# A change to a kernel

A Trainium2 kernel in Tile. Each change is traced through the code before it is run; then its result is given, and at the end why.

## The inputs

From the reference program:

~~~python
D_MODEL = 1024
BATCH = 1
SEQ = 512
DEPTH = 2
GRID_W = 64
CTX_LEN = 256
N_BRANCH = 4
BRANCH_W = 512
HY_CH = 512
HY_ORDER = 2
HY_BANDS = 16
HY_EMB = 1 + 2 * HY_BANDS
HY_FFN = 64
HY_MIN_DECAY = 3.07
HY_MAX_DECAY = 15.35
GA_HEADS = 4
GA_KV = 2
GA_HD = 128
ML_HEADS = 4
ML_HD = 128
ML_CHUNK = 64
ML_GATES = 2 * 2 * ML_HEADS
WA_HEADS = 8
WA_KV = 2
WA_HD = 64
WINDOW = 128
Q_BLOCK = 128
ROPE_BASE = 10000.0
D_FF = 4 * D_MODEL
EPS = 1e-6
NEG_INF = -1e30
HY_COLS = 3 * HY_CH
GA_COLS = (GA_HEADS + 2 * GA_KV) * GA_HD
ML_COLS = 4 * ML_HEADS * ML_HD + ML_GATES
WA_COLS = (WA_HEADS + 2 * WA_KV) * WA_HD
GATE_COLS = N_BRANCH * D_MODEL
N_IN = HY_COLS + GA_COLS + ML_COLS + WA_COLS + GATE_COLS
kernel_name = "hybrid_parallel_gated_diffusion_block"
_first_inputs = setup_inputs
_narrow_inputs = setup_inputs
~~~

The reference program's inputs, by name, type and shape:

~~~text
x: float32 [1, 512, 1024]
c: float32 [1, 1024]
ctx: float32 [1, 256, 1024]
c_ctx: float32 [1024]
w_mod: float32 [2, 1024, 6144]
b_mod: float32 [2, 6144]
ln1_g: float32 [2, 1024]
ln2_g: float32 [2, 1024]
w_in: float32 [2, 1024, 9488]
hy_conv_w: float32 [2, 3, 1536]
hy_conv_b: float32 [2, 1536]
hy_pe_w1: float32 [2, 33, 64]
hy_pe_b1: float32 [2, 64]
hy_freq: float32 [2, 2, 64]
hy_pe_w2: float32 [2, 64, 64]
hy_pe_b2: float32 [2, 64]
hy_pe_w3: float32 [2, 64, 2048]
hy_decay: float32 [2, 2048]
hy_skip: float32 [2, 2, 512]
ga_q_g: float32 [2, 128]
ga_k_g: float32 [2, 128]
ml_conv_w: float32 [2, 3, 1024]
ml_conv_b: float32 [2, 1024]
ml_gate_b: float32 [2, 16]
ml_norm_g: float32 [2, 512]
wa_sink: float32 [2, 8]
w_up: float32 [2, 4, 512, 1024]
w_out: float32 [2, 1024, 1024]
mlp_w1: float32 [2, 1024, 4096]
mlp_b1: float32 [2, 4096]
mlp_w2: float32 [2, 4096, 1024]
mlp_b2: float32 [2, 1024]
final_g: float32 [1024]
~~~

## The kernel

This version passes the check below. Parts that the changes do not touch are left out, as marked.

~~~python
import itertools
import math
from collections import deque
from contextlib import ExitStack
import numpy as np
import concourse.bass as bass
import concourse.tile as tile
from concourse import mybir
from concourse._compat import with_exitstack
F32 = mybir.dt.float32
F32R = mybir.dt.float32r
I32 = mybir.dt.int32
AF = mybir.ActivationFunctionType
ALU = mybir.AluOpType
AX = mybir.AxisListType
PSUM = bass.MemoryType.PSUM
DRAM = bass.MemoryType.DRAM
P = 128
D = 1024
KD = D // P
SEQ = 512
CTX = 256
TOT = SEQ + CTX
DEPTH = 2
EPS = 1e-6
NEG = -1e30
HY0, GA0, ML0, WA0, GT0 = 0, 1536, 2560, 4624, 5392
LAT = (0, SEQ)
CTXS = (SEQ, CTX)
# ... lines 30 to 38 stand in the diff
        self.lab, self.body, self.pre, self.kind, self.end, self.after = lab, body, pre, kind, end, after
        self.loaded = False
VROWS = [
    ("b_mod", 48), ("ln1_g", 8), ("ln2_g", 8), ("hy_conv_w", 36), ("hy_conv_b", 12), ("hy_skip", 8),
# ... lines 43 to 45 left out
def host_constants():
# ... lines 47 to 51 left out
    pos = np.arange(SEQ)
    row, col = (pos // 64).astype(f4), (pos % 64).astype(f4)
    for nm, hd in (("ga", 128), ("wa", 64)):
# ... lines 55 to 66 left out
        tt = np.arange(n // 2)
# ... lines 68 to 71 left out
        b0 = np.arange(n // 2)
# ... lines 73 to 87 left out
def hybrid_block(ctx: ExitStack, tc: tile.TileContext, I, C, out, dbg=None, stop=None):
    nc = tc.nc
    dbg = dbg or {}
    cp = ctx.enter_context(tc.tile_pool(name="const", bufs=1))
    hp = ctx.enter_context(tc.tile_pool(name="hpool", bufs=1))
    rp = ctx.enter_context(tc.tile_pool(name="raw", bufs=4))
    wp = ctx.enter_context(tc.tile_pool(name="wsplit", bufs=6))
    sp = ctx.enter_context(tc.tile_pool(name="slots", bufs=1))
    tp = ctx.enter_context(tc.tile_pool(name="tiny", bufs=18))
    pp = ctx.enter_context(tc.tile_pool(name="psum", bufs=1, space=PSUM))
    dp = ctx.enter_context(tc.tile_pool(name="scratch", bufs=1, space=DRAM))
    cnt, ph, clk, last, busy = [0], ["pre"], [0.0], [None], [False]
    def uid(s):
        cnt[0] += 1
        return f"{ph[0]}__{s}_{cnt[0]}"
    def slot(dt=F32, name="s"):
        return sp.tile([P, TOT], dt, tag="t", name=uid(name), bufs=NT)
    def big(dt=F32, name="s"):
        return sp.tile([P, 1024], dt, tag="s", name=uid(name), bufs=NS)
    def tiny(w, name="t"):
        return tp.tile([P, w], F32, tag=f"t{w}", name=uid(name))
    def p2():
        return pp.tile([P, 1024], F32, tag="p2", name=uid("p2"), bufs=2)
    def p1():
        return pp.tile([P, 512], F32, tag="p1", name=uid("p1"), bufs=2)
# ... lines 113 to 120 left out
    def acc_tile(segs, filler=False):
        if filler:
            return [(t0, n, pf1()[:, :n]) for t0, n in segs]
        w, t = span(segs), p2()
        return [(w.start, w.stop - w.start, t[:, w])]
    def dram(shape, name):
        return dp.tile(shape, F32, tag=name, name=name)
    def dump(name, ap, dst=None):
        if name in dbg:
            nc.sync.dma_start(dbg[name] if dst is None else dst(dbg[name]), ap)
    def const(name, shape, src=None, dt=F32, eng=None):
        t = cp.tile(shape, dt, tag=name, name=name)
        if src is not None:
            (eng or nc.sync).dma_start(t, src)
        return t
    def ts(o, i, a, b, op0, op1=None, eng=None):
        if op1 is None:
            (eng or nc.vector).tensor_scalar(o, i, a, None, op0)
        else:
            (eng or nc.vector).tensor_scalar(o, i, a, b, op0, op1)
    def tt(o, a, b, op, eng=None):
        (eng or nc.vector).tensor_tensor(o, a, b, op)
    def stt(o, a, s, b, op0, op1):
        nc.vector.scalar_tensor_tensor(o, a, s, b, op0, op1)
    def act(o, i, f, bias=0.0, scale=1.0, accum=None):
        if accum is None:
            nc.scalar.activation(o, i, f, bias=bias, scale=scale)
        else:
            nc.scalar.activation(o, i, f, bias=bias, scale=scale, accum_out=accum)
    def low(H, L, src, heng=None, leng=None):
# ... lines 151 to 154 left out
        tt(L, src, H.bitcast(F32), ALU.subtract, eng=leng)
    def after(ins, prev):
        if prev is not None:
            tc.add_manual_dep(ins.ins, prev.ins.name, mybir.DependencyInfo(
# ... lines 159 to 163 left out
    def mm(ps, a, b, start, stop_, pos=None):
        n = int(np.prod(ps.shape[1:]))
        if a.dtype == F32R:
            cost = n * (0.43e-3 if n >= 256 else 1.7e-3)
        else:
            cost = max(n * 1.7e-3, 0.214)
        if pos is None:
            in_order(nc.tensor.matmul(ps, lhsT=a, rhs=b, start=start, stop=stop_), cost)
        else:
            in_order(nc.tensor.matmul(ps, lhsT=a, rhs=b, start=start, stop=stop_, tile_position=pos),
                     cost * ps.shape[0] / P)
    def mm3(ps, a, b, start, stop_):
        mm(ps, a[0], b[0], start, False)
        mm(ps, a[0], b[1], False, False)
        mm(ps, a[1], b[0], False, stop_)
    def tr(o, i):
        n = i.partition_size() if hasattr(i, "partition_size") else i.shape[0]
        in_order(nc.tensor.transpose(o, i, ident[:n, :n]), 0.109)
    ident = const("ident", [P, P], C["ident"], eng=nc.scalar)
    mask_r = const("mask_r", [P, 3 * P], dt=F32R)
    ident_r = const("ident_r", [P, P], dt=F32R)
# ... lines 185 to 188 left out
    inv_d = const("inv_d", [P, 1])
# ... lines 190 to 198 left out
    vbase, r0 = {}, 0
    for nm, cnt_ in VROWS:
        vbase[nm] = r0
# ... lines 202 to 205 left out
        vt = cp.tile([P, 256], F32, tag=f"vec{l}", name=f"vec{l}")
# ... lines 207 to 227 left out
        def turn(early):
            ps = p1()
            if early:
                tr(ps[:, 0:EARLY], raw[0][0:EARLY, :P])
                nc.vector.tensor_copy(vt[:, 0:EARLY], ps[:, 0:EARLY])
                return
            for j in range(2):
                tr(ps[:, j * P : (j + 1) * P], raw[j][:, :P])
            nc.vector.tensor_copy(vt[:, EARLY:256], ps[:, EARLY:256])
        return vt, loads, turn
    def vcol(vt, nm, i=0):
        b = vbase[nm] + i
        return vt[:, b : b + 1]
    def rawtile():
        return rp.tile([P, 512], F32, tag="raw", name=uid("raw"))
# ... lines 243 to 245 left out
    def load(src):
        raw = rawtile().rearrange("p (k n) -> p k n", k=4)
        if callable(src):
            src(raw)
        else:
            newest[0] = nc.sync.dma_start(raw, src.rearrange("(k p) n -> p k n", p=P))
        H, L = whalf()
        low(H, L, raw, leng=nc.gpsimd)
# ... lines 254 to 271 stand in the diff
            clk[0] += lat or 0.0
    def span(segs):
        a = min(s[0] for s in segs)
# ... lines 275 to 289 stand in the diff
    cc = slot(name="cc")
    nc.sync.dma_start(cc[0:8, :P], I["c"].rearrange("a (k p) -> (a k) p", p=P))
    nc.sync.dma_start(cc[8:16, :P], I["c_ctx"].rearrange("(k p) -> k p", p=P))
    scp = const("scp", [P, KD, 32])
    nc.gpsimd.memset(scp, 0.0)
# ... lines 295 to 303 left out
    modT = [const(f"modT{l}", [P, 48, 2]) for l in range(DEPTH)]
# ... lines 305 to 312 left out
    def mod_block(l, vt, j):
        S = {}
        def pre(b, x):
            def f():
                S[b, x] = rawtile().rearrange("p (k n) -> p k n", k=4)
                c0 = j * 512 + b * P
                nc.sync.dma_start(S[b, x], I["w_mod"][l][512 * x : 512 * x + 512, c0 : c0 + P].rearrange("(k p) n -> p k n", p=P))
            return f
        def body(b, x):
# ... lines 322 to 332 left out
        def finish():
            mod_finish(l, vt, j, S["ev"])
            return
            yield
        lab = f"mod{l}"
        us = [Unit(lab, body(b, x), pre(b, x), "r", end=x == 1) for b in range(4) for x in range(2)]
# ... lines 339 to 372 stand in the diff
        def turn(e, ins):
            after(ins, tail.get(e))
# ... lines 375 to 382 stand in the diff
                for k in ks:
                    T[k] = slot(name="nt")
                def first(k):
# ... lines 386 to 392 stand in the diff
                        turn("A", A.activation(t, t, AF.Identity, bias=col(sh, k), scale=col(sc, k)))
                        turn("A", A.copy(H, t))
                        turn("P", G.tensor_tensor(L, t, H.bitcast(F32), ALU.subtract))
                    else:
# ... lines 397 to 403 stand in the diff
                second(4 * x)
                first(4 * x + 2)
                second(4 * x + 1)
                second(4 * x + 2)
                second(4 * x + 3)
        yield WT["nm"]
    def conv3(u, ps, w0, w1, w2, b):
        cuts = []
        for t0, n, ap in ps:
            cuts += [(t0, n, ap)] if n <= 512 else [(t0, 512, ap[:, :512]), (t0 + 512, n - 512, ap[:, 512:])]
        for t0, n, ap in cuts:
# ... lines 415 to 419 left out
    def sine(o, src, b, fr, n):
        a, r = fslot(name="sa"), fslot(name="sr")
        A, R = a[0:64, :n], r[0:64, :n]
# ... lines 423 to 430 left out
        return nc.scalar.activation(o, A, AF.Sin, bias=0.0, scale=1.0)
    def filter_hidden(l, n, eng):
# ... lines 433 to 435 left out
        eng.dma_start(mw[0:64, 64:128], I["hy_pe_w2"][l])
        cols = tiny(8, "fcol")
        for j, src in enumerate((I["hy_pe_b1"][l], I["hy_pe_b2"][l], I["hy_freq"][l, 0], I["hy_freq"][l, 1])):
            eng.dma_start(cols[0:64, j : j + 1], src.rearrange("(p o) -> p o", o=1))
        yield 5.0
        ps = pf1()
# ... lines 442 to 448 stand in the diff
        sine(h2[0:64, :n], ps[0:64, :n], cols[0:64, 1:2], cols[0:64, 3:4], n)
        sines[l, n] = nc.scalar.copy(h2s[0:64, :n], h2[0:64, :n])
        tt(h2s[64:128, :n], h2[0:64, :n], h2s[0:64, :n].bitcast(F32), ALU.subtract)
        hidden[l, n] = h2s
        yield 8.0
    hidden, sines, begun = {}, {}, set()
# ... lines 455 to 457 left out
        for nm in ("fc", "fs"):
# ... lines 459 to 476 left out
    def filter_spectrum(l, n, inputs):
        kt, nb = n // P, n // 256
        h2, sd = hidden[l, n], spec[l, n]
        tabs, rs, parts, fetch, ahead = inputs
        for i, (o, hf) in enumerate(parts):
# ... lines 482 to 512 left out
            for ri in range(2):
                for b in range(nb):
# ... lines 515 to 520 left out
                    od, kk = fslot(name="od"), fslot(name="kk")
# ... lines 522 to 530 left out
            pc = pf1()
            for c in range(2):
                mm(pc[:, c : c + 1], acc[:, c * P : (c + 1) * P], ones, True, True)
            r0 = o * 4 + hf * 2
            rsqrt_cols(rs[:, r0 : r0 + 2], pc[:, 0:2], 2)
            yield WT["sp4"]
    def filters(l, ns):
        for n in ns:
# ... lines 539 to 545 stand in the diff
            inputs = spectrum_inputs(l, n)
            yield 9.0
            yield from wait
# ... lines 549 to 555 stand in the diff
        while busy[0]:
# ... lines 557 to 571 stand in the diff
    def tokens_major(v, segs):
        dst = p2()
        for t0, n in segs:
# ... lines 575 to 581 stand in the diff
        nc.sync.dma_start(cos, C["wa_cos"])
        nc.sync.dma_start(sin, C["wa_sin"])
        sink = sinks[l]
        def rope(ps, sg):
# ... lines 586 to 599 left out
        half = lambda r: slice(64 * r, 64 * r + 64)
# ... lines 601 to 608 left out
        def stack_k(s):
            HH, L = [slot(F32R, "wkH") for _ in range(2)], slot(F32R, "wkL")
# ... lines 611 to 616 left out
        full = [LAT, CTXS]
        nblk = 6 if CTXS in segs else 4
        K, Q, Y, PY = {}, {}, {}, {}
        def query(j):
            def perm(raw, x):
                for r in range(2):
                    c0 = WA0 + (j + 4 * r) * 64
                    nc.sync.dma_start(raw[:, :, r * 64 : r * 64 + 64],
                                      wcols(I["w_in"][l][:, c0 : c0 + 64], x).rearrange("(k p) n -> p k n", p=P))
            def use(ps):
                Q[j] = rope(ps, segs)
            return 0, segs, perm, use
# ... lines 629 to 635 stand in the diff
        V = slot(name="wV")
        done = nc.vector.tensor_copy(V[:, :TOT], pt[:, :TOT])
        if l == 0:
            after(nc.vector.tensor_copy(mask_r, mask_w), done)
        kHH, kL = stack_k(rope2(*K[0], full))
        yield WT["waq"]
        Q[0] = stack_q(rope2(*Q[0], segs), segs)
# ... lines 643 to 647 left out
        def step(j, i, r):
                    X = Q[j][r]
                    tp_ = slice(0, P)
                    h = j + 4 * r
                    rr = slice(64 * r, 64 * r + 64)
                    tq = slice(i * P, (i + 1) * P)
                    if i < 4:
                        k0, k1 = max(0, (i - 1) * P), min(SEQ, (i + 2) * P)
# ... lines 656 to 692 stand in the diff
                    px = p2()
                    for b in range(o // P):
                        tr(px[:, b * P : (b + 1) * P], pr[:, b * P : (b + 1) * P])
# ... lines 696 to 719 left out
    def global_branch(l, vt, mov, segs, ymk):
        w = span(segs)
        full = [LAT, CTXS]
# ... lines 723 to 725 left out
        def take(ps, nm, lat=True):
# ... lines 727 to 759 left out
        K, Q, Y = {}, {}, {}
# ... lines 761 to 768 left out
        def query(h):
            def use(ps):
                Q[h] = take(ps, "ga_q_g")
            return GA0 + h * P, segs, None, use
# ... lines 773 to 827 left out
    def mlstm_branch(l, vt, mov, segs, ymk):
        w = span(segs)
        full = [LAT, CTXS]
# ... lines 831 to 835 left out
        W = []
# ... lines 837 to 862 left out
        b0 = vbase["ml_norm_g"]
# ... lines 864 to 867 left out
            def use(nm, f):
                def g(ps):
                    T[nm] = f(ps)
                return g
# ... lines 872 to 887 left out
        def columns():
# ... lines 889 to 902 left out
            B, A, M = slot(name="mB"), slot(name="mA"), slot(name="mM")
# ... lines 904 to 925 left out
            R = big(name="mR")
# ... lines 927 to 1157 left out
        done = set()
# ... lines 1159 to 1199 left out
    def gate_units(l, n, m, mov, segs, put, after=0.0):
        W, T = {}, {}
        src = I["w_in"][l][:, GT0 + n * D + m * P : GT0 + n * D + (m + 1) * P]
        def pre(x):
            def f():
                W[x] = load(wcols(src, x))
# ... lines 1206 to 1208 left out
                T["ps"] = acc_tile(segs, True)
# ... lines 1210 to 1213 left out
    def pipe(gens, depth=2):
# ... lines 1215 to 1233 left out
    jobs, side, mods = deque(), deque(), deque()
    cur = [None, 0.0, None]
    def prefetch():
        for q, kind in ((jobs, "w"), (mods, "r")):
            n = 1 if cur[0] is not None and cur[0].kind == kind else 0
            for u in itertools.islice(q, 6):
                if u.pre is None:
                    continue
                if n >= 2 or not u.loaded and u.after > clk[0] + 1e-6:
                    break
# ... lines 1244 to 1250 stand in the diff
            return [cur[2]] if cur[2] else []
        return [q for q in (side, mods, jobs) if q]
    def next_fill():
# ... lines 1254 to 1265 stand in the diff
            cur[2] = None if cur[0].end else q
            prefetch()
        if cur[1] > t:
            ph[0] = mine
# ... lines 1270 to 1277 left out
    def run(lab, gen, pace=0):
        ready, i = clk[0], 0
# ... lines 1280 to 1293 left out
    def drain():
        while cur[0] is not None or jobs or side or mods:
            if not fill_step():
                clk[0] = max(next_fill(), clk[0] + 0.05)
# ... lines 1298 to 1306 left out
        u.body = one(u)
        side.append(u)
    def up_weights(l, n, m):
        src = I["w_up"][l, n][:, m * P : (m + 1) * P]
# ... lines 1311 to 1323 left out
    def merge_units(l, n, mov, segs, yd, gd=None, first=False):
        w = span(segs)
        T = {}
        after = clk[0] + 6.0
# ... lines 1328 to 1363 left out
    def last_merge(l, n, gd, segs, yd, out_):
        w = span(segs)
        ys = y_load(yd, w, lambda: slot(F32R, "y0"), 3)
        Ws = [up_weights(l, n, m) for m in range(2)]
# ... lines 1368 to 1377 left out
        for m in range(KD):
# ... lines 1379 to 1395 left out
            H, L = yslot(), big(F32R, "mL")
            low(H[:, w], L[:, w], ac[:, w])
            out_.append((H, L))
    def residual(x, ps, g, k):
        for t0, n, ap in ps:
            for a, b, v in ((0, SEQ, 0), (SEQ, TOT, 1)):
# ... lines 1402 to 1435 stand in the diff
                H, L = yslot(), big(F32R, "aL")
# ... lines 1437 to 1448 stand in the diff
                        v = 0 if t0 == 0 else 1
# ... lines 1450 to 1462 stand in the diff
    toks, pbs = [], []
    silu_c()
    side_steps("spec0", filters(0, (SEQ, CTX)))
    fill_step()
    for j in range(6):
        t = big(name="xin")
        src = I["x"][0][j * P : (j + 1) * P, :] if j < 4 else I["ctx"][0][(j - 4) * P : (j - 3) * P, :]
        nc.sync.dma_start(t, src)
# ... lines 1471 to 1497 stand in the diff
                    k = half * 4 + kk
# ... lines 1499 to 1523 stand in the diff
    def mod_units(l, js):
        blocks = [mod_block(l, vts[l], j) for j in js]
        us = list(blocks[0][0])
        for a, b in zip(blocks, blocks[1:] + [None]):
            if b is not None:
# ... lines 1529 to 1546 stand in the diff
        for k in range(KD):
            if f"h{l}" in dbg:
                dump(f"h{l}", hH[:, k, :].bitcast(F32), lambda d, k=k: d[k])
        def late():
            spill(xs, w)
# ... lines 1552 to 1554 left out
        def store_to(n, m):
            def put(ps):
                sg = gslot()
                evac(sg, ps)
                nc.sync.dma_start(gd[n][m][:, w], sg[:, w])
# ... lines 1560 to 1579 stand in the diff
                vloads(True, nc.sync)
                vloads(False, nc.sync)
            if n == 0 and l == 0:
# ... lines 1583 to 1587 left out
            if n:
                jobs.extend(merge_units(l, n, mov, segs, yds[n], gd.get(n), first=n == 3))
        drain()
        sc2 = mod_scale(l, vt, 4, "ln2_g")
        run(f"mg0x{l}", merge)
        ts(modT[l][:, 16:24, :], modT[l][:, 16:24, :], 0.5, None, ALU.mult)
# ... lines 1594 to 1618 stand in the diff
    pf = p1()
# ... lines 1620 to 1639 stand in the diff
        "mlp_w1", "mlp_b1", "mlp_w2", "mlp_b2", "final_g"]
def kernel(**inputs):
    import concourse.bacc as _bacc
# ... lines 1643 to 1645 left out
    def add(dst, name, key, a):
        a = np.ascontiguousarray(a)
        arrays[key] = a
        dst[name] = nc.dram_tensor(key, a.shape, mybir.dt.from_np(a.dtype), kind="ExternalInput").ap()
# ... lines 1650 to 1658 left out
~~~

## The check

Each version is built for the chip and then run in the instruction-level simulator with its race detector on. The run must end, and the outputs must be finite and agree with the reference within bounds. A version can fail by a data race, a semaphore race, a deadlock, NaN or inf, wrong values, a read of memory that it has not written, or a refusal by the build. The simulator fills memory that was never written with NaN and refuses most reads of bytes that still belong to an earlier tile. Tile gives a tile its slot at its first write; tiles of one tag take their slots in the order in which the code first writes them, while other ready work may be reordered; a deadlock over slots is found when the kernel is built.

## Change 1, to the kernel above

~~~diff
--- before.py
+++ after.py
@@ -30,9 +30,9 @@
 NT, NS = 17, 8
 LEAD = 7.0
 PACE = {"hy0": 6, "hy1": 0}
-WT = {"wa1": 4.0, "wa2": 1.2, "waq": 6.0, "wak": 3.0, "gap": 5.0, "gaq": 2.0, "ga1": 4.0, "ga2": 1.4, "gas": 6.0,
+WT = {"wa1": 4.0, "wa2": 1.4, "waq": 6.0, "wak": 3.0, "gap": 5.0, "gaq": 2.0, "ga1": 4.0, "ga2": 1.4, "gas": 6.0,
      "mla": 5.0, "mlb": 3.5, "mlc": 1.7, "mld": 4.0, "mlh": 5.0, "ml1": 1.0, "ml2": 5.0, "ml3": 2.5, "hy1": 3.0, "hy2": 1.6, "hy3": 4.5, "hy4": 5.0, "hy5": 3.0,
-     "sp1": 3.0, "sp2": 2.5, "sp3": 1.2, "sp4": 0.5, "eager": 1, "hold": 0.5, "lr": 7.0, "ns": 2.5, "nm": 3.0}
+     "sp1": 3.0, "sp2": 2.5, "sp3": 1.2, "sp4": 0.5, "eager": 1, "hold": 0.5, "lr": 7.0, "gr": 5.0, "lw": 7.0, "x0": 9.0, "x2": 18.0, "x3": 5.9, "ns": 2.3, "nm": 3.0, "n1": 2.0}
 MAGIC = 12582912.0
 class Unit:
     def __init__(self, lab, body, pre=None, kind=None, end=False, after=0.0):
@@ -254,18 +254,21 @@
         return H, L
     def wcols(src, x):
         return src[512 * x : 512 * x + 512]
-    def proj(ps, halves, mov):
+    def proj(pieces, halves, mov):
         last_ = len(halves) - 1
         for x, half in enumerate(halves):
             if half is None:
                 continue
             H, L = half
-            for t0, n, ap in ps:
+            for t0, n, ap in pieces:
                 for a, c in [(t0, n)] if n <= 512 else [(t0, 512), (t0 + 512, n - 512)]:
+                    ps, q = ap[:, a - t0 : a - t0 + c], slice(a, a + c)
                     for k in range(4):
                         bH, bL = mov(4 * x + k)
-                        mm3(ap[:, a - t0 : a - t0 + c], (H[:, k, :], L[:, k, :]), (bH[:, a : a + c], bL[:, a : a + c]),
-                            x == 0 and k == 0, x == last_ and k == 3)
+                        mm(ps, H[:, k, :], bH[:, q], x == 0 and k == 0, False)
+                        mm(ps, H[:, k, :], bL[:, q], False, False)
+                    for k in range(4):
+                        mm(ps, L[:, k, :], mov(4 * x + k)[0][:, q], False, x == last_ and k == 3)
                     yield 0.0
     def now(g):
         for lat in g:
@@ -275,15 +278,18 @@
         b = max(s[0] + s[1] for s in segs)
         return slice(a, b)
     def rsqrt_cols(o, src, n, scale=1.0):
-        a, y, t = tiny(8, "ra"), tiny(8, "ry"), tiny(8, "rt")
-        A, Y, T = a[:, :n], y[:, :n], t[:, :n]
+        a, y, t, p = (tiny(8, x) for x in ("ra", "ry", "rt", "rp"))
+        A, Y, T, Q = a[:, :n], y[:, :n], t[:, :n], p[:, :n]
         ts(A, src, scale, EPS, ALU.mult, ALU.add)
-        ts(Y.bitcast(I32), A.bitcast(I32), -0.5, float(0x5F3759DF), ALU.mult, ALU.add)
-        ts(A, A, -0.5, None, ALU.mult)
-        for i in range(3):
-            tt(T, Y, Y, ALU.mult)
-            tt(T, T, A, ALU.mult)
-            stt(o if i == 2 else Y, T, 1.5, Y, ALU.add, ALU.mult)
+        ts(Y.bitcast(I32), A.bitcast(I32), -0.5, float(0x5F1FFFF9), ALU.mult, ALU.add)
+        tt(T, Y, Y, ALU.mult)
+        stt(T, T, -0.703952253, A, ALU.mult, ALU.mult)
+        stt(Y, T, 1.681914091, Y, ALU.add, ALU.mult)
+        tt(T, Y, Y, ALU.mult)
+        tt(T, T, A, ALU.mult)
+        ts(Q, T, 0.375, -1.25, ALU.mult, ALU.add)
+        tt(Q, Q, T, ALU.mult)
+        stt(o, Q, 1.875, Y, ALU.add, ALU.mult)
     def bcast_cols(ps, cols, n):
         for j in range(n):
             mm(ps[:, j * P : (j + 1) * P], cols[:, j : j + 1].to_broadcast([P, P]), ident, True, True)
@@ -339,34 +345,41 @@
         return us, Unit(lab, finish(), end=True)
     def mod_scale(l, vt, which, gname):
         t = cp.tile([P, KD, 2], F32, tag=f"msc{l}{which}", name=f"msc{l}_{which}")
-        g = vt[:, vbase[gname] : vbase[gname] + KD].unsqueeze(2).to_broadcast([P, KD, 2])
-        stt(t, modT[l][:, which * 8 : which * 8 + 8, :], 1.0, g, ALU.add, ALU.mult)
+        for x in range(2):
+            mod_scale_half(t, l, vt, which, gname, x)
         return t
-    def rms_stat(xs, segs, got, by_seg=False):
-        w = span(segs)
-        a = slot(name="ssq")
-        if by_seg:
-            order = [(k, slice(t0, t0 + n)) for t0, n in segs for k in range(KD)]
-        else:
-            order = [(k, w) for k in range(KD - 1)] + [(KD - 1, slice(t0, t0 + n)) for t0, n in segs]
-        for k, q in order:
-            if k == 0:
-                act(a[:, q], xs[0][:, q], AF.Square)
-            else:
-                s2 = slot(name="sq")
-                act(s2[:, q], xs[k][:, q], AF.Square)
-                tt(a[:, q], a[:, q], s2[:, q], ALU.add, eng=nc.gpsimd if k % 3 == 0 and not by_seg else None)
-        yield 8.0
-        ps, pb, r = p1(), p2(), tiny(8, "r")
-        for t0, n in segs:
-            for j in range(t0 // P, (t0 + n) // P):
-                mm(ps[:, j : j + 1], a[:, j * P : (j + 1) * P], inv_d, True, True)
-            js = slice(t0 // P, (t0 + n) // P)
-            rsqrt_cols(r[:, js], ps[:, js], js.stop - js.start)
+    def mod_scale_half(t, l, vt, which, gname, x):
+        g0, k0 = vbase[gname] + 4 * x, which * 8 + 4 * x
+        g = vt[:, g0 : g0 + 4].unsqueeze(2).to_broadcast([P, 4, 2])
+        stt(t[:, 4 * x : 4 * x + 4, :], modT[l][:, k0 : k0 + 4, :], 1.0, g, ALU.add, ALU.mult)
+    def rms_stat(xs, a, t0, n):
+        q, js = slice(t0, t0 + n), range(t0 // P, (t0 + n) // P)
+        act(a[:, q], xs[0][:, q], AF.Square)
+        for k in range(1, KD):
+            s2 = slot(name="sq")
+            act(s2[:, q], xs[k][:, q], AF.Square)
+            if k < KD - 1:
+                tt(a[:, q], a[:, q], s2[:, q], ALU.add, eng=nc.gpsimd if k % 3 == 0 else None)
+        yield WT["n1"]
+        ps, r = p1(), tiny(8, "r")
+        for x, t in enumerate((a, s2)):
+            for j in js:
+                mm(ps[:, 4 * x + j - js[0] : 4 * x + j - js[0] + 1], t[:, j * P : (j + 1) * P], inv_d, True, True)
+        m = tiny(8, "m")
+        nc.vector.tensor_copy(m[:, : len(js)], ps[:, : len(js)])
+        tt(m[:, : len(js)], m[:, : len(js)], ps[:, 4 : 4 + len(js)], ALU.add)
+        rsqrt_cols(r[:, : len(js)], m[:, : len(js)], len(js))
         yield WT["ns"]
-        bcast_cols(pb, r, w.stop // P)
-        got.append(pb)
-    def norm_mod(xs, segs, pb, sc, sh, hH, hL):
+        pb = p1()
+        bcast_cols(pb, r, len(js))
+        return lambda c0, c: pb[:, c0 - t0 : c0 - t0 + c]
+    def norm_piece(xs, a, piece, made, done, sc, sh, hH, hL):
+        while piece not in made:
+            yield 0.3
+        pbf = yield from rms_stat(xs, a, *piece)
+        yield from norm_mod(xs, [piece], pbf, sc, sh, hH, hL)
+        done.add(piece)
+    def norm_mod(xs, segs, pbf, sc, sh, hH, hL, ready=lambda x: True):
         w = span(segs)
         pc = slot(name="rs")
         tail = {}
@@ -375,8 +388,11 @@
             tail[e] = ins
         A, V, G = nc.scalar, nc.vector, nc.gpsimd
         for x in range(2):
+            while not ready(x):
+                yield 0.3
             for t0, n in segs:
-                q, v = slice(t0, t0 + n), 0 if t0 == 0 else 1
+                q, v = slice(t0, t0 + n), 0 if t0 < SEQ else 1
+                pb = pbf(t0, n) if x == 0 else None
                 ks = range(4 * x, 4 * x + 4)
                 T = {}
                 col = lambda m, k: m[:, k, v : v + 1]
@@ -386,7 +402,7 @@
                     if k % 4 == 3:
                         turn("P", G.tensor_tensor(T[k][:, q], xs[k][:, q], pc[:, q], ALU.mult))
                     else:
-                        turn("V", V.scalar_tensor_tensor(T[k][:, q], xs[k][:, q], col(sc, k), pb[:, q], ALU.mult, ALU.mult))
+                        turn("V", V.scalar_tensor_tensor(T[k][:, q], xs[k][:, q], col(sc, k), pc[:, q] if x else pb, ALU.mult, ALU.mult))
                 def second(k):
                     t, H, L = T[k][:, q], hH[:, k, q], hL[:, k, q]
                     if k % 4 == 3:
@@ -397,7 +413,7 @@
                         turn("A", A.activation(H, t, AF.Identity, bias=col(sh, k)))
                         turn("V", V.scalar_tensor_tensor(L, t, col(sh, k), H.bitcast(F32), ALU.add, ALU.subtract))
                 if x == 0:
-                    turn("A", A.copy(pc[:, q], pb[:, q]))
+                    turn("A", A.copy(pc[:, q], pb))
                 first(4 * x + 3)
                 first(4 * x)
                 first(4 * x + 1)
@@ -442,7 +458,7 @@
         mm(ps[0:64, :n], mw[0:33, 0:64], zt[0:33, :n], True, True)
         h1 = fslot(name="h1")
         sine(h1[0:64, :n], ps[0:64, :n], cols[0:64, 0:1], cols[0:64, 2:3], n)
-        yield 6.0
+        yield max(6.0, 17.0 - clk[0])
         ps = pf1()
         mm(ps[0:64, :n], mw[0:64, 64:128], h1[0:64, :n], True, True)
         h2, h2s = fslot(name="h2"), yslot()
@@ -539,7 +555,7 @@
             wait = filter_hidden(l, n, nc.scalar if l == 0 and n == SEQ else nc.sync)
             next(wait)
             yield 0.0
-            if l:
+            if n == SEQ:
                 yield from wait
                 while l not in begun:
                     yield 0.5
@@ -549,7 +565,7 @@
             yield from filter_spectrum(l, n, inputs)
     def hview(hH, hL):
         return lambda k: (hH[:, k, :], hL[:, k, :])
-    def intake(l, specs, mov):
+    def intake(l, specs, mov, paired=None):
         def weights(col, segs, permute, use):
             w = I["w_in"][l][:, col : col + P]
             return [load((lambda raw, x=x: permute(raw, x)) if permute else wcols(w, x)) for x in range(2)]
@@ -557,15 +573,41 @@
             yield 0.4
         busy[0] = True
         ahead = weights(*specs[0])
+        if paired:
+            second = weights(*specs[1])
         yield LEAD
         for i, (col, segs, permute, use) in enumerate(specs):
             W = ahead
+            if paired and i < 2:
+                if i == 0:
+                    Ws = W, second
+                    ps2 = [acc_tile(t[1]) for t in specs[:2]]
+                    yield from paired(ps2, Ws, mov)
+                else:
+                    ahead = weights(*specs[2])
+                use(ps2[i])
+                continue
             if i + 1 < len(specs):
                 ahead = weights(*specs[i + 1])
             ps = acc_tile(segs)
             yield from proj(ps, W, mov)
             use(ps)
         busy[0] = False
+    def by_halves(ps, W, mov):
+        for x in range(2):
+            for a in range(2):
+                yield from proj(ps[a], [None] * x + [W[a][x]] + [None] * (1 - x), mov)
+    def by_pieces(pieces, done):
+        def f(ps, W, mov):
+            for t0, n in pieces:
+                while (t0, n) not in done:
+                    yield 0.3
+                for a in range(2):
+                    yield from proj([(t0, n, cutout(ps[a], t0, n))], W[a], mov)
+        return f
+    def cutout(ps, t0, n):
+        b0, _, ap = next(p for p in ps if p[0] <= t0 and t0 + n <= p[0] + p[1])
+        return ap[:, t0 - b0 : t0 - b0 + n]
     def evac(dst, ps, f=None):
         for t0, n, ap in ps:
             (f or nc.scalar.copy)(dst[:, t0 : t0 + n], ap)
@@ -575,7 +617,7 @@
             for j in range(t0 // P, (t0 + n) // P):
                 tr(dst[:, j * P : (j + 1) * P], v[:, j * P : (j + 1) * P])
         return dst
-    def window_branch(l, vt, mov, segs, ymk, late):
+    def window_branch(l, vt, mov, segs, ymk, late, paired):
         w = span(segs)
         cs = big(name="wcs")
         cos, sin = cs[:, 0:512], cs[:, 512:1024]
@@ -629,7 +671,7 @@
         def use_k(ps):
             K[0] = rope(ps, full)
         vs = slot(name="vT")
-        yield from intake(l, [(WA0 + 640, full, None, lambda ps: evac(vs, ps)), (WA0 + 512, full, None, use_k), query(0)], mov)
+        yield from intake(l, [(WA0 + 640, full, None, lambda ps: evac(vs, ps)), (WA0 + 512, full, None, use_k), query(0)], mov, paired)
         ts(sink[:, 8:16], sink[:, 0:8], 8.0, None, ALU.mult)
         late()
         pt = tokens_major(vs, full)
@@ -656,37 +698,20 @@
                     else:
                         k0, k1 = 0, 0
                     nb = k1 - k0
-                    ss = p2()
-                    c0 = 256 if nb <= 256 else 512
+                    ss, w0, o = p2(), 512 - nb, nb + 256
+                    nc.vector.tensor_copy(ss[:, TOT : TOT + 1], sink[:, 8 + h : 9 + h])
                     if nb:
-                        mm(ss[:, 0:nb], X[:, tq], kHH[r][:, k0:k1], True, False)
-                        mm(ss[:, 0:nb], X[rr, tq], kL[rr, k0:k1], False, False)
+                        mm(ss[:, w0:512], X[:, tq], kHH[r][:, k0:k1], True, False)
+                        mm(ss[:, w0:512], X[rr, tq], kL[rr, k0:k1], False, False)
                         m0 = P if i == 0 else 0
-                        mm(ss[:, 0:nb], ident_r, mask_r[:, m0 : m0 + nb], False, True)
-                    else:
-                        c0 = 0
-                    mm(ss[:, c0 : c0 + 256], X[:, tq], kHH[r][:, SEQ:TOT], True, False)
-                    mm(ss[:, c0 : c0 + 256], X[rr, tq], kL[rr, SEQ:TOT], False, True)
+                        mm(ss[:, w0:512], ident_r, mask_r[:, m0 : m0 + nb], False, True)
+                    mm(ss[:, 512:TOT], X[:, tq], kHH[r][:, SEQ:TOT], True, False)
+                    mm(ss[:, 512:TOT], X[rr, tq], kL[rr, SEQ:TOT], False, True)
                     st = tiny(8, "wst")
                     pr = slot(name="wp")
-                    runs = [(0, c0 + 256)] if c0 <= nb else [(0, nb), (c0, 256)]
-                    for x, (a, n) in enumerate(runs):
-                        nc.vector.tensor_reduce(st[:, x : x + 1], ss[:, a : a + n], AX.X, ALU.max)
-                    if len(runs) == 2:
-                        stt(st[:, 2:3], st[:, 0:1], st[:, 1:2], sink[:, 8 + h : 9 + h], ALU.max, ALU.max)
-                        ts(st[:, 2:3], st[:, 2:3], -0.125, None, ALU.mult)
-                    else:
-                        ts(st[:, 2:3], st[:, 0:1], sink[:, 8 + h : 9 + h], -0.125, ALU.max, ALU.mult)
-                    o = 0
-                    for x, (a, n) in enumerate(runs):
-                        act(pr[:, o : o + n], ss[:, a : a + n], AF.Exp, bias=st[:, 2:3], scale=0.125,
-                            accum=st[:, 3 + x : 4 + x])
-                        o += n
-                    act(st[:, 5:6], sink[:, h : h + 1], AF.Exp, bias=st[:, 2:3])
-                    if len(runs) == 2:
-                        stt(st[:, 6:7], st[:, 3:4], st[:, 4:5], st[:, 5:6], ALU.add, ALU.add)
-                    else:
-                        tt(st[:, 6:7], st[:, 3:4], st[:, 5:6], ALU.add)
+                    nc.vector.tensor_reduce(st[:, 0:1], ss[:, w0 : TOT + 1], AX.X, ALU.max)
+                    ts(st[:, 1:2], st[:, 0:1], -0.125, None, ALU.mult)
+                    act(pr[:, 0 : o + 1], ss[:, w0 : TOT + 1], AF.Exp, bias=st[:, 1:2], scale=0.125, accum=st[:, 6:7])
                     nc.vector.reciprocal(st[:, 7:8], st[:, 6:7])
                     ts(pr[:, 0:o], pr[:, 0:o], st[:, 7:8], None, ALU.mult)
                     yield WT["wa1"]
@@ -1244,7 +1269,7 @@
                 if not u.loaded:
                     ph[0] = u.lab
                     u.pre()
-                    u.loaded, u.after = True, clk[0] + (LEAD if kind == "w" else WT["lr"])
+                    u.loaded, u.after = True, clk[0] + WT["lw" if kind == "w" else "lr"]
                 n += 1
     def queues():
         if cur[2] is not None:
@@ -1254,12 +1279,20 @@
         if cur[0] is not None:
             return cur[1]
         return min([q[0].after for q in queues()] + [1e9])
+    def ready(q, t):
+        for u in q:
+            if u.after > t or u.pre and not u.loaded:
+                return False
+            if u.end:
+                return True
+            t += WT["gr"] if u.kind == "w" else 0.1
+        return True
     def fill_step():
         mine, t = ph[0], clk[0] + 1e-6
         if cur[0] is None:
             prefetch()
             ph[0] = mine
-            q = next((q for q in queues() if q[0].after <= t and (q[0].loaded or not q[0].pre)), None)
+            q = next((q for q in queues() if ready(q, t)), None)
             if q is None or q is jobs and cur[2] is None and side and side[0].after <= t + WT["hold"]:
                 return False
             cur[0], cur[1] = q.popleft(), 0.0
@@ -1402,34 +1435,50 @@
                 a, b = max(a, t0), min(b, t0 + n)
                 if a < b:
                     stt(x[:, a:b], ap[:, a - t0 : b - t0], g[:, k, v : v + 1], x[:, a:b], ALU.mult, ALU.add)
-    def out_proj(l, mov, segs):
-        xs = []
+    def out_proj(l, mov, segs, xs, pieces, made):
         w = span(segs)
+        last2 = []
         for k in range(KD):
             x = slot(name="x")
             nc.sync.dma_start(x[:, w], xd[k][:, w])
             W = [load(wcols(I["w_out"][l][:, k * P : (k + 1) * P], h)) for h in range(2)]
             ps = acc_tile(segs)
-            now(proj(ps, W, lambda i: mov[i]))
-            residual(x, ps, modT[l][:, 16:24, :], k)
             xs.append(x)
             if k == KD - 2:
                 prefetch()
                 ph[0] = f"out{l}"
-        return xs
-    def mlp(l, vt, xs, mov, segs, near_end):
+            if k < KD - 2:
+                yield from proj(ps, W, lambda i: mov[i])
+                residual(x, ps, modT[l][:, 16:24, :], k)
+            else:
+                last2.append((k, W, ps))
+        for t0, n in pieces:
+            for k, W, ps in last2:
+                part = [(t0, n, cutout(ps, t0, n))]
+                yield from proj(part, W, lambda i: mov[i])
+                residual(xs[k], part, modT[l][:, 16:24, :], k)
+            made.add((t0, n))
+    def mlp(l, vt, xs, mov, segs, near_end, first2, pieces, made, tail):
         w = span(segs)
         g2 = modT[l][:, 40:48, :]
         gb = const(f"g2b{l}", [P, 16])
         gbv = gb.rearrange("p (k v) -> p k v", v=2)
         tt(gbv, g2, vt[:, vbase["mlp_b2"] : vbase["mlp_b2"] + KD].unsqueeze(2).to_broadcast([P, KD, 2]), ALU.mult)
+        def weights1(f):
+            return [load(wcols(I["mlp_w1"][l][:, f * P : (f + 1) * P], h)) for h in range(2)]
         def up(c):
-            a = []
+            a, early = [], []
             for j in range(4):
                 f = c * 4 + j
-                ps = acc_tile(segs)
-                W = [load(wcols(I["mlp_w1"][l][:, f * P : (f + 1) * P], h)) for h in range(2)]
-                yield from proj(ps, W, mov)
+                if c == 0 and j < 2:
+                    if j == 0:
+                        early = [(acc_tile(segs), weights1(i)) for i in range(2)]
+                        yield from first2([e[0] for e in early], [e[1] for e in early], mov)
+                    ps = early[j][0]
+                else:
+                    ps = acc_tile(segs)
+                    W = weights1(f)
+                    yield from proj(ps, W, mov)
                 r, q = slot(name="mr"), slot(name="mq")
                 evac(r, ps, lambda d, a: act(d, a, AF.Relu, bias=vcol(vt, "mlp_b1", f)))
                 tt(q[:, w], r[:, w], r[:, w], ALU.mult, eng=nc.gpsimd)
@@ -1437,12 +1486,12 @@
                 low(H[:, w], L[:, w], q[:, w])
                 a.append((H, L))
             return a
+        def weights2(c, m):
+            return load(I["mlp_w2"][l][c * 512 : (c + 1) * 512, m * P : (m + 1) * P])
         def down(c, a):
             for m in range(KD):
-                if c == 7 and m in (1, 6):
-                    near_end(m == 6)
                 ps = acc_tile(segs)
-                W = load(I["mlp_w2"][l][c * 512 : (c + 1) * 512, m * P : (m + 1) * P])
+                W = weights2(c, m)
                 yield from proj(ps, [W], lambda k: a[k])
                 if c == 0:
                     for t0, n in segs:
@@ -1450,13 +1499,30 @@
                         q = slice(t0, t0 + n)
                         ts(xs[m][:, q], xs[m][:, q], gbv[:, m, v : v + 1], None, ALU.add)
                 residual(xs[m], ps, g2, m)
+        def down_last(a):
+            last2 = []
+            for m in range(KD):
+                if m in (1, 6):
+                    near_end(m == 6)
+                W, ps = weights2(7, m), acc_tile(segs)
+                if m < KD - 2:
+                    yield from proj(ps, [W], lambda k: a[k])
+                    residual(xs[m], ps, g2, m)
+                else:
+                    last2.append((m, W, ps))
+            for t0, n in pieces:
+                for m, W, ps in last2:
+                    part = [(t0, n, cutout(ps, t0, n))]
+                    yield from proj(part, [W], lambda k: a[k])
+                    residual(xs[m], part, g2, m)
+                made.add((t0, n))
         prev = None
         for c in range(8):
             a = yield from up(c)
             if prev is not None:
                 yield from down(c - 1, prev)
             prev = a
-        yield from down(7, prev)
+        tail.append(down_last(prev))
     full = [LAT, CTXS]
     vts = {}
     xs = [slot(name="x") for _ in range(KD)]
@@ -1471,27 +1537,31 @@
         toks.append(t)
     vts[0], vloads0, vturn = load_vectors(0)
     vloads0(True, nc.sync)
-    fill_step()
     stage = [hp.tile([P, KD * TOT], F32, tag=t, name=uid("stage")).rearrange("p (u n) -> p u n", n=512) for t in ("hH", "hL")]
     early = []
+    EARLY_BLOCKS = (0, 2, 1, 3)
     mask_w = slot(name="mask_w")[:, : 3 * P]
-    for i in range(8):
-        j, x = i // 2, i % 2
-        src = I["w_mod"][0][512 * x : 512 * x + 512, j * 512 : (j + 1) * 512].rearrange("(k p) n -> p k n", p=P)
-        if i == 6:
-            nc.sync.dma_start(mask_w, C["mask_w"])
-        if j < 3:
-            dst = stage[i // 3][:, (i % 3) * 4 : (i % 3) * 4 + 4, :]
-            nc.sync.dma_start(dst, src)
-            early += [dst[:, k, :] for k in range(4)]
-        else:
-            for y in range(2):
-                dst = big(name="stage").rearrange("p (u n) -> p u n", n=512)
-                nc.sync.dma_start(dst, src[:, 2 * y : 2 * y + 2, :])
-                early += [dst[:, k, :] for k in range(2)]
-    def turn_x():
+    def load_block(i):
+        for x in range(2):
+            j = EARLY_BLOCKS[i]
+            src = I["w_mod"][0][512 * x : 512 * x + 512, j * 512 : (j + 1) * 512].rearrange("(k p) n -> p k n", p=P)
+            if i < 2:
+                dst = stage[i][:, 4 * x : 4 * x + 4, :]
+                nc.sync.dma_start(dst, src)
+                early.extend(dst[:, k, :] for k in range(4))
+            else:
+                for y in range(2):
+                    dst = big(name="stage").rearrange("p (u n) -> p u n", n=512)
+                    nc.sync.dma_start(dst, src[:, 2 * y : 2 * y + 2, :])
+                    early.extend(dst[:, k, :] for k in range(2))
+    for i in range(4):
+        load_block(i)
+    nc.sync.dma_start(mask_w, C["mask_w"])
+    def stat_x():
+        ss, r = const("ss", [P, 12]), tiny(8, "r")
         for pr in range(3):
-            yield max(0.0, 9.0 + 3.0 * pr - clk[0])
+            yield max(0.0, WT["x0"] + 3.0 * pr - clk[0])
+            c = slice(pr * 256, pr * 256 + 256)
             for half in range(2):
                 ps = p2()
                 for kk in range(4):
@@ -1499,25 +1569,43 @@
                     for j in range(2):
                         tr(ps[:, kk * 256 + j * P : kk * 256 + (j + 1) * P], toks[2 * pr + j][:, k * P : (k + 1) * P])
                 for kk in range(4):
-                    (nc.scalar.copy if kk % 2 else nc.vector.tensor_copy)(
-                        xs[half * 4 + kk][:, pr * 256 : pr * 256 + 256], ps[:, kk * 256 : kk * 256 + 256])
-    def stat_x():
-        yield from turn_x()
-        yield from rms_stat(xs, full, pbs, by_seg=True)
+                    nc.vector.tensor_copy(xs[half * 4 + kk][:, c], ps[:, kk * 256 : kk * 256 + 256])
+            for j in (2 * pr, 2 * pr + 1):
+                sq = slot(name="sq")
+                for x in range(2):
+                    act(sq[:, :512], toks[j][:, 512 * x : 512 * x + 512], AF.Square, accum=ss[:, 6 * x + j : 6 * x + j + 1])
+        tt(ss[:, 0:6], ss[:, 0:6], ss[:, 6:12], ALU.add)
+        rsqrt_cols(r[:, 0:6], ss[:, 0:6], 6, scale=1.0 / D)
+        yield WT["ns"]
+        pb = p2()
+        bcast_cols(pb, r, 6)
+        pbs.append(pb)
     def early_mod():
         turn_c()
-        yield max(0.0, 22.0 - clk[0])
+        yield max(0.0, WT["x2"] - clk[0])
         vturn(True)
-        for j in range(4):
-            yield max(0.0, 23.0 + 5.9 * j - clk[0])
+        for i, j in enumerate(EARLY_BLOCKS):
+            yield max(0.0, WT["x2"] + 1.0 + WT["x3"] * i - clk[0])
             ps = pf1()
             for k in range(KD):
                 g = k % 4
-                mm(ps[32 * g : 32 * g + 32, :], scp[:, k, :], early[8 * j + k], k < 4, k >= 4, pos=(0, 32 * g))
+                mm(ps[32 * g : 32 * g + 32, :], scp[:, k, :], early[8 * i + k], k < 4, k >= 4, pos=(0, 32 * g))
             ev = gslot()
             nc.scalar.copy(ev[:, 0:512], ps)
             yield 1.0
             mod_finish(0, vts[0], j, ev)
+            if i % 2:
+                mod_scale_half(sc1, 0, vts[0], 1, "ln1_g", i // 2)
+                scaled.add(i // 2)
+        begun.add(0)
+    sc1, scaled = cp.tile([P, KD, 2], F32, tag="msc01", name="msc0_1"), set()
+    def first_norm():
+        while 0 not in scaled or not pbs:
+            yield 0.3
+        hH, hL = (hp.tile([P, KD, TOT], F32R, tag=t, name=uid(t)) for t in ("hH", "hL"))
+        first.extend((hH, hL))
+        yield from norm_mod(xs, full, lambda t0, n: pbs[0][:, t0 : t0 + n], sc1, modT[0][:, 0:8, :], hH, hL, lambda x: x in scaled)
+    first = []
     def spill(xs, w):
         for k in range(KD):
             after(nc.sync.dma_start(xd[k][:, w], xs[k][:, w]), newest[0])
@@ -1529,18 +1617,28 @@
                 us += b[0]
             us.append(a[1])
         return us
-    run("mod0", pipe([stat_x(), early_mod()]))
+    def norms(pieces, made, sc, sh, hH, hL):
+        hdone.clear()
+        a = slot(name="ssq")
+        return [norm_piece(xs, a, p, made, hdone, sc, sh, hH, hL) for p in pieces]
+    def then(done, pieces, f):
+        while not all(p in done for p in pieces):
+            yield 0.5
+        f()
+    hdone = set()
+    run("mod0", pipe([stat_x(), early_mod(), first_norm()], 3))
     for l in range(DEPTH):
         segs = full if l < DEPTH - 1 else [LAT]
         w = span(segs)
         vt = vts[l]
-        sc1 = mod_scale(l, vt, 1, "ln1_g")
-        hH = hp.tile([P, KD, TOT], F32R, tag="hH", name=uid("hH"))
-        hL = hp.tile([P, KD, TOT], F32R, tag="hL", name=uid("hL"))
         begun.add(l)
-        if l:
-            run(f"norm{l}", rms_stat(xs, full, pbs))
-        run(f"norm{l}", norm_mod(xs, full, pbs[-1], sc1, modT[l][:, 0:8, :], hH, hL))
+        if l == 0:
+            hH, hL = first
+        else:
+            sc1 = mod_scale(l, vt, 1, "ln1_g")
+            hH = hp.tile([P, KD, TOT], F32R, tag="hH", name=uid("hH"))
+            hL = hp.tile([P, KD, TOT], F32R, tag="hL", name=uid("hL"))
+            before = tail + norms(full, made, sc1, modT[l][:, 0:8, :], hH, hL)
         if l + 1 < DEPTH:
             vts[l + 1], vloads, vturn1 = load_vectors(l + 1)
         mov = hview(hH, hL)
@@ -1560,20 +1658,26 @@
             return put
         if l == 0:
             mods.extend(mod_units(l, range(4, 12)))
-        for n in (2, 0):
-            for m in range(KD):
-                jobs.extend(gate_units(l, n, m, mov, segs, store_to(n, m)))
+        def first_jobs():
+            for n in (2, 0):
+                for m in range(KD):
+                    jobs.extend(gate_units(l, n, m, mov, segs, store_to(n, m)))
+        if l == 0:
+            first_jobs()
         yds = {}
         for n, lab, branch in ((3, "wa", window_branch), (1, "ga", global_branch), (2, "ml", mlstm_branch),
                                (0, "hy", hyena_branch)):
             yds[n], mk = ymaker(l, n, segs)
             res, extra = [], []
             if n == 3:
-                extra = [late]
+                extra = [late, by_pieces(full, hdone) if l else by_halves]
             elif n == 0:
                 merge = last_merge(l, 0, gd[0], segs, yds[0], res)
                 extra = [lambda: next(merge)]
-            run(f"{lab}{l}", branch(l, vt, mov, segs, mk, *extra), pace=PACE.get(f"{lab}{l}", 0))
+            strand = branch(l, vt, mov, segs, mk, *extra)
+            if l and n == 3:
+                strand = pipe(before + [then(hdone, full, first_jobs), strand], 9)
+            run(f"{lab}{l}", strand, pace=PACE.get(f"{lab}{l}", 0))
             if n == 3 and l == 0:
                 vturn(False)
             if n == 2 and l == 0:
@@ -1594,25 +1698,22 @@
         ph[0] = f"out{l}"
         if l + 1 < DEPTH:
             mods.extend(mod_units(l + 1, range(4)))
-        xs = out_proj(l, res, segs)
-        for k in range(KD):
-            dump(f"xm{l}", xs[k][:, w], lambda d, k=k: d[k][:, w])
         hH = hp.tile([P, KD, TOT], F32R, tag="hH", name=uid("hH"))
         hL = hp.tile([P, KD, TOT], F32R, tag="hL", name=uid("hL"))
-        run(f"nrm2x{l}", rms_stat(xs, segs, pbs))
-        run(f"nrm2x{l}", norm_mod(xs, segs, pbs[-1], sc2, modT[l][:, 24:32, :], hH, hL))
-        def next_layer(late):
+        pieces = segs if len(segs) > 1 else [(0, 256), (256, 256)]
+        xs, made, tail, xmade = [], set(), [], set()
+        before = [out_proj(l, res, segs, xs, pieces, xmade)] + norms(pieces, xmade, sc2, modT[l][:, 24:32, :], hH, hL)
+        def next_layer(late, l=l):
             mine = ph[0]
             if l + 1 < DEPTH and not late:
-                drain()
                 side_steps(f"spec{l + 1}", filters(l + 1, (SEQ,)))
             elif l + 1 < DEPTH:
                 mods.extend(mod_units(l + 1, range(4, 12)))
                 prefetch()
             ph[0] = mine
-        run(f"mlp{l}", mlp(l, vt, xs, hview(hH, hL), segs, next_layer), pace=10)
-        for k in range(KD):
-            dump(f"xo{l}", xs[k][:, w], lambda d, k=k: d[k][:, w])
+        body = mlp(l, vt, xs, hview(hH, hL), segs, next_layer, by_pieces(pieces, hdone), pieces, made, tail)
+        run(f"mlp{l}", pipe(before + [body], 9), pace=10)
+        drain()
     ph[0] = "fin"
     fg = slot(name="fg")
     nc.sync.dma_start(fg[0:8, :P], I["final_g"].rearrange("(k p) -> k p", p=P))
@@ -1620,20 +1721,26 @@
     tr(pf[:, 0:8], fg[0:8, :P])
     fgc = tiny(8, "fgc")
     nc.vector.tensor_copy(fgc, pf[:, 0:8])
-    run("fin", rms_stat(xs, [LAT], pbs))
-    pb = pbs[-1]
-    for k in range(KD):
-        stt(xs[k][:, :SEQ], xs[k][:, :SEQ], fgc[:, k : k + 1], pb[:, :SEQ], ALU.mult, ALU.mult)
-    for j in range(4):
-        ps = p2()
+    a = slot(name="ssq")
+    def finish(t0, n):
+        while (t0, n) not in made:
+            yield 0.3
+        pbf = yield from rms_stat(xs, a, t0, n)
+        q = slice(t0, t0 + n)
         for k in range(KD):
-            tr(ps[:, k * P : (k + 1) * P], xs[k][:, j * P : (j + 1) * P])
-        o = big(name="o")
-        if j % 2:
-            nc.scalar.copy(o, ps)
-        else:
-            nc.vector.tensor_copy(o, ps)
-        nc.sync.dma_start(out[0][j * P : (j + 1) * P, :], o)
+            stt(xs[k][:, q], xs[k][:, q], fgc[:, k : k + 1], pbf(t0, n), ALU.mult, ALU.mult)
+        yield 2.0
+        for j in range(t0 // P, (t0 + n) // P):
+            ps = p2()
+            for k in range(KD):
+                tr(ps[:, k * P : (k + 1) * P], xs[k][:, j * P : (j + 1) * P])
+            o = big(name="o")
+            if j % 2:
+                nc.scalar.copy(o, ps)
+            else:
+                nc.vector.tensor_copy(o, ps)
+            nc.sync.dma_start(out[0][j * P : (j + 1) * P, :], o)
+    run("fin", pipe(tail + [finish(*p) for p in pieces], 9))
 _INS = ["x", "c", "ctx", "c_ctx", "w_mod", "b_mod", "ln1_g", "ln2_g", "w_in", "hy_conv_w", "hy_conv_b",
         "hy_pe_w1", "hy_pe_b1", "hy_freq", "hy_pe_w2", "hy_pe_b2", "hy_pe_w3", "hy_decay", "hy_skip",
         "ga_q_g", "ga_k_g", "ml_conv_w", "ml_conv_b", "ml_gate_b", "ml_norm_g", "wa_sink", "w_up", "w_out",
~~~

### Trace

1. The hunks in order.
- Constants: `WT` values; the printed uses are yield times, and lookups such as `WT["lw" if kind == "w" else "lr"]`.
- `proj`: H·H and H·L first, then four L·H per chunk.
- `rsqrt_cols`: new seed and polynomial, a fourth tile of tag `t8`.
- `mod_scale_half`, `rms_stat`, `norm_piece`, `norm_mod`: per-piece statistics, `p1` banks in place of `p2`.
- Filters: gate on `n == SEQ`.
- `intake`, `by_halves`, `by_pieces`, `cutout`: two accumulators open together.
- Window step: the sink goes to PSUM column 768, one softmax run.
- `prefetch`/`fill_step`: `ready` checks a whole group.
- `out_proj`, `mlp`, `down_last`: last two columns by pieces, as strands.
- Startup: stage blocks in order 0,2,1,3; squares from token-major rows.
- Main loop and final norm: strands in `pipe`.

2. `proj`. For x=0, k=0 the first `mm` has start true; every later one has start false; the stop falls on x=last, k=3 in the L loop. All 24 products (3 per k over 8 k) remain. The chunk of width 768 splits at 512, one bank each. With `[None] + [W]`, `last_` is 1 and x=1 never starts, so it adds to x=0. With `[W, None]` no stop is given until the second call. The Trainium skill's PSUM page says that last_mm has no observable effect, so the split leaves the sum intact.

3. `rsqrt_cols`. With A=x: T=Y², T=−0.703952·Y²·x, Y=Y(1.681914+T). This is 0.70395·Y·(2.38924−xY²), the partner of the seed 0x5F1FFFF9. Then T=xY², Q=(0.375T−1.25)T, o=(Q+1.875)Y. At T=1 the factor is 1. A is no longer scaled by −0.5, as the new formula needs. Each tile is written before it is read.

4. `rms_stat` for (0,512): columns 0..3 from `a`, 4..7 from `s2` (k=7, left out of the running sum). `m` copies 0..3 and adds 4..7: one PSUM input per Vector instruction. Each column is its own start/stop group, so clearing bits over the bank loses no sum. `pb = p1()` holds 4·128=512 columns, one bank; (512,256) gives 256. `pbf` subtracts t0. `pb` is read at x=0 directly after it is made, and x=1 takes `pc`; no yield falls between, so two pieces cannot hold both `p1` slots against each other. GpSimd reads `pc` in SBUF only.

5. Window softmax. i=0: k 0..256, nb=256, w0=256, mask from 128; reads 256..769. i=1: nb=384, w0=128, reads 128..769 (641=o+1 columns). i=4: nb=0, w0=512, reads 512..769. All are contiguous and written. Does the start=True matmul at 512:768, in the bank holding column 768, erase the sink? It clears bits, not bytes, and no later matmul names column 768. The value is 8·sink, so scale 0.125 and bias −0.125·max give the old extra term; `accum` includes it. `pr` is normalised over 0:o only. Vector write and matmul in one bank are tracked by Tile.

6. Startup stage. 12 units of 512 per stage tile; block i=0 uses stage[0] units 0..7, i=1 uses stage[1]. `early` gains 8 entries per block, matching `early[8 * i + k]`. `first_norm` takes tags `hH`/`hL` with one slot: are stage reads still to come? It waits for 0 in `scaled`, added after i=1's matmuls, and i=2,3 live in `big`. Blocks 0 and 2 give modT 0..3 and 8..11, exactly shift and scale for k 0..3; blocks 1 and 3 give 4..7 and 12..15 for x=1.

7. `big` slots: 6 `toks` plus 8 halves against NS=8. Six stage loads wait for `toks` to be released. The readers of `toks` are transposes and squares, which write `p2`, `xs`, `sq`, `ss`; none takes a `big` slot, so they can run first. All twelve `ss` columns are written by accumulators before `tt(ss[:, 0:6]...)`.

8. Slots of tag `t`: eight `xs`, `ssq`, `pc`, four `nt` and transient `sq`. In `norm_mod` the only yield besides the last is the ready wait, between x values, when only `pc` is held. So the norm itself needs about 14 of 17, `mask_w` included at the start about 15.

9. `p2` pairs. `down_last` holds two tiles for m=6,7 over both pieces; the window intake then writes two more. Could a window matmul precede the CTXS matmuls in code? LAT must first pass n1 2.0, ns 2.3 and nm 3.0, while `down_last` yields 0.0 over about 2.6 of matmul cost. The order holds on the printed times.

10. Pieces (0,256) and (256,256) share a bank. `by_pieces` and `out_proj` complete piece 0 before piece 1 starts, so cleared bits hurt no open sum. The residual read of piece 0 beside writes of piece 1 is serialised by Tile.

11. Weight halves, `bufs=6`. In layer 1 the intake holds 4 and `down_last` 2: 6. In the MLP `early` takes 4 and `last2` in `out_proj` another 4. If the body starts before `out_proj` reaches k=7, eight live halves would meet and block for ever. This turns on `pipe`, left out. `out_proj` is first in the list and yields 0.0 throughout; if earlier strands go first, its halves are all used before `weights1` runs. The printed lines do not settle it.

12. `ready` needs every unit up to `end` loaded, while `prefetch` loads two. `mod_block` ends at x==1, so groups of two satisfy it. Gate and merge groups are partly left out; a group with three loads would never be ready. Left open.

13. Handover: `before = tail + norms(full, made, ...)` uses layer 0's `made` and `xs` before they are rebound. `drain()` follows the MLP run, so modT for layer 1 is written before `mod_scale`. `down(6)` is the last inside the loop and `down_last` handles c=7; no chunk is lost.

14. Weighing. Every printed numeric path closes. The remaining risk is a hang from weight slots (step 11) or unready groups (step 12), both on unprinted lines. The riskiest new access is the sink in column 768, closed by `ss[:, 512:TOT]` ending before it and by starts clearing bits only. The forecast is a pass, with deadlock the alternative.

Verdict before the run: it passes the check (chance of passing: 66 in 100).

### Result

The version passed the check.

## Why change 1 passed

A near version read memory that it had not written, or went out of bounds:

~~~text
RuntimeError: Attempt to read data for sbuf tensor modT1_106 (id: 17) accessed memory that's uninitialized
~~~

From that version to this one:

~~~diff
--- before.py
+++ after.py
@@ -1707,5 +1707,4 @@
             mine = ph[0]
             if l + 1 < DEPTH and not late:
-                drain()
                 side_steps(f"spec{l + 1}", filters(l + 1, (SEQ,)))
             elif l + 1 < DEPTH:
@@ -1715,4 +1714,5 @@
         body = mlp(l, vt, xs, hview(hH, hL), segs, next_layer, by_pieces(pieces, hdone), pieces, made, tail)
         run(f"mlp{l}", pipe(before + [body], 9), pace=10)
+        drain()
     ph[0] = "fin"
     fg = slot(name="fg")
~~~

The change lets the last column pass of layer 0's MLP run inside layer 1's first strand: `mlp` ends with `tail.append(down_last(prev))`, and layer 1 builds `before = tail + norms(full, made, ...)`. Just before that it emits `sc1 = mod_scale(l, vt, 1, "ln1_g")`, which reads `modT[1]` columns 8 to 15. Their writers are fill units, queued by `mods.extend(mod_units(l + 1, range(4)))`, which writes columns 0 to 15. `drain()` loops while `mods` is not empty, so placed after `run(f"mlp{l}", ...)` it emits all of them before the loop reaches layer 1.

Once those units were queued, the near version's next `drain()` was in `next_layer`, reached through `near_end(m == 6)` at m=1 of `down_last`. That generator now runs in layer 1, after `mod_scale`. Units still queued at the end of the MLP run were therefore written later in the code than the read, and the message reports uninitialized `modT1_106`. The reading instruction is not named; `mod_scale_half` is the likely one.

The rule, from the code and the message: Tile orders a read only after writes already emitted.

The trace in hindsight. Step 13 decided it: "`drain()` follows the MLP run, so modT for layer 1 is written before `mod_scale`" is the line that separates the two versions. Step 14 nevertheless named the sink column as riskiest.

One count is off. Step 8's "about 15" adds `mask_w` to a set that includes `ssq` and leaves out the two `vraw` slots of `load_vectors(0)`, which `vturn(False)` reads only after the window branch; startup sums into the constant `ss`, so eight `xs`, two `vraw`, `mask_w`, `pc` and four `nt` make 16 before `sq`.

Steps 9, 11 and 12 rested on left-out `pipe` or job lines. The pass settles that neither the weight slots nor an unready group hangs this build; on the chip, not run.

To carry over. When a strand's tail is deferred past a loop iteration, list every side effect called from that tail, such as a queue drain, and check that the next iteration's first reads still come after the writes it used to force.
